# Two-layer token mixer: pooling plus attention, then spatial gating, two sequences

A Trainium2 kernel in Tile, and a series of changes to it. Each change is traced through the code, then its result is given.

The kernel runs two sequences, A and B, through an even layer (windowed pooling and multi-head attention) and an odd layer (a gated spatial mixer), splitting operands into high and low halves, mostly fp16, so that three matmul passes (two in `scores`) recover nearly fp32 products. Most SBUF buffers are views of one large tile, `arena`, whose offsets `make_plan` computes from spans noted in an earlier trace; small per-partition values live in `kept` and in one ring per role. Attention walks 16 units a call, for a pair of heads: `scores` fills PSUM and writes `Exp` weights, `split` runs one unit behind and transposes the halves into a `self.pt` tile, and `pv(g)` multiplies them with V. Projection work sits in `self.fillers` and is issued between units. The tile framework tracks every read and write of the shared tiles in traced order and emits the semaphore waits.

## The inputs

The reference program's inputs, by name, type and shape:

~~~text
x_prompt: float32 [1, 1024, 1024]
x_sample: float32 [1, 1024, 1024]
norm_e: float32 [1, 1024]
w_in_e: float32 [1, 1024, 2304]
pool_w: float32 [1, 4, 128, 128]
pool_scale: float32 [1, 512]
q_norm: float32 [1, 64]
k_norm: float32 [1, 64]
w_out_e: float32 [1, 1024, 1024]
norm_o: float32 [1, 1024]
w_in_o: float32 [1, 1024, 3072]
sgu_norm: float32 [1, 1024]
w_s: float32 [1, 8, 128, 128]
b_s: float32 [1, 8, 128]
w_out_o: float32 [1, 1024, 1024]
~~~

## The kernel

This version passes the check below.

~~~python
from collections import deque
from contextlib import ExitStack, contextmanager, nullcontext
import numpy as np
import concourse.bass as bass
import concourse.tile as tile
from concourse import bass_isa, mybir
from concourse._compat import with_exitstack
F32 = mybir.dt.float32
F32R = mybir.dt.float32r
F16 = mybir.dt.float16
BF16 = mybir.dt.bfloat16
I32 = mybir.dt.int32
AF = mybir.ActivationFunctionType
ALU = mybir.AluOpType
AX = mybir.AxisListType
PSUM = bass.MemoryType.PSUM
P = 128
L = 1024
D = 1024
NT = L // P
NK = D // P
HD = 64
EPS = 1e-6
WINDOWS = (2, 4, 8, 16)
PU, PZ, QC, KC, AZ = 0, 512, 1024, 1536, 1792
PAD = 8
W_PAD = L + 2 * PAD
RING = 96
ARENA = 186 * 1024
GRAIN = 512
class Arena:
    def __init__(self, nc, pool, plan=None):
        self.tile = pool.tile([P, ARENA // 4], F32, name="arena")
        self.nc, self.plan = nc, plan
        self.spans, self.held, self.now = [], {}, 0.0
    def get(self, shape, dtype, long=False):
        self.now += 1
        size = int(np.prod(shape[1:])) * mybir.dt.size(dtype)
        at = self.plan[len(self.spans)] if self.plan else 0
        t = self.tile[:, at // 4:(at + size) // 4]
        if dtype is not F32:
            t = t.bitcast(dtype)
        t = shaped(t, shape)
        self.held[id(t)] = (len(self.spans), t)
        self.spans.append([self.now, None, size, long])
        return t
    def free(self, *tiles):
        for t in tiles:
            n, _ = self.held.pop(id(t))
            self.now += 1
            self.spans[n][1] = self.now
    def finish(self):
        for s in self.spans:
            s[1] = self.now if s[1] is None else s[1]
def shaped(t, shape):
    if len(shape) == 2:
        return t
    names = [f"a{i}" for i in range(len(shape) - 1)]
    return t.rearrange(f"p ({' '.join(names)}) -> p {' '.join(names)}", **dict(zip(names[1:], shape[2:])))
def make_plan(spans):
    end = max(s[1] for s in spans)
    order = sorted(range(len(spans)), key=lambda i: (-(spans[i][2] >= 16384), -spans[i][3], -(spans[i][1] - spans[i][0]) * spans[i][2]))
    for _ in range(TRIES):
        plan, stuck = tried(spans, order, end)
        if stuck is None:
            return plan
        order.remove(stuck)
        order.insert(next((n for n, i in enumerate(order) if spans[i][2] < 16384), 0), stuck)
    raise MemoryError("no space")
def tried(spans, order, end):
    placed, plan = [], [None] * len(spans)
    for i in order:
        t0, t1, size, long = spans[i]
        g = -(-size // GRAIN) * GRAIN
        clash = sorted((at, at + n) for a, b, at, n in placed if a <= t1 and b >= t0)
        holes, last = [], 0
        for lo, hi in clash + [(ARENA, ARENA)]:
            if lo - last >= g:
                holes.append((last, lo))
            last = max(last, hi)
        if not holes:
            return None, i
        spots = set()
        for lo, hi in holes:
            spots |= {lo, hi - g}
            spots |= {at + n for _, _, at, n in placed if lo <= at + n <= hi - g}
        best = None
        for at in sorted(spots):
            near = [(t0 - b if b < t0 else a - t1) for a, b, o, n in placed if o < at + g and o + n > at]
            slack = min(near, default=end)
            score = (min(slack, end * SLACK) if not long else 0, -at)
            if best is None or score > best[0]:
                best = (score, at)
        plan[i] = best[1]
        placed.append((t0, t1, best[1], g))
    return plan, None
TRIES = 40
SLACK = 0.035
AHEAD = 6
class Weights:
    def __init__(self, k, order, ahead):
        self.k, self.noting, self.ahead = k, order is None, ahead
        self.order = order or []
        self.at = 0
        self.ready = deque()
        self.scale = {}
    def fill(self):
        while self.at < len(self.order):
            if self.ready and sum(r[0][2] for r in self.ready) + self.order[self.at][2] > self.ahead:
                return
            self.ready.append((self.order[self.at],) + self.make(*self.order[self.at]))
            self.at += 1
    def make(self, *block):
        with self.k.as_role("weights"):
            return self.made(*block)
    def made(self, name, col, n, turn):
        k, nc = self.k, self.k.nc
        src = k.w[name].rearrange("(kt p) n -> p kt n", p=P)[:, :, col:col + n]
        step = 1024 // n
        raws = []
        for i in range(0, NK, step):
            raw = k.get([P, step, n], F32)
            nc.sync.dma_start(out=raw, in_=src[:, i:i + step, :])
            raws.append(raw)
        if (name, col) not in self.scale:
            am = k.tiny([P, len(raws)])
            for i, raw in enumerate(raws):
                k.amax(am[:, i:i + 1], raw)
            self.scale[name, col] = k.scales(am, len(raws), 14, keep=f"{name}{col}")
        d, s = self.scale[name, col]
        if n == P:
            both = k.get([P, 2, NK, n], F16)
            tiles, halves = [both], [both[:, 0], both[:, 1]]
        else:
            tiles = halves = [k.get([P, NK, n], F16) for _ in range(2)]
        for i, raw in enumerate(raws):
            hi = halves[0][:, i * step:(i + 1) * step, :]
            lo = halves[1][:, i * step:(i + 1) * step, :]
            nc.scalar.activation(out=hi, in_=raw, func=AF.Copy, scale=s[:, 0:1])
            nc.vector.scalar_tensor_tensor(out=lo, in0=raw, scalar=s[:, 0:1], in1=hi, op0=ALU.mult, op1=ALU.subtract)
            k.free(raw)
        return (halves, tiles), d
    def take(self, name, col, n, turn):
        if self.noting:
            self.order.append((name, col, n, turn))
        if not self.ready:
            self.fill()
        key, (halves, self.k.blocks[id(halves)]), d = self.ready.popleft()
        assert key == (name, col, n, turn)
        return halves, d
class Ring:
    def __init__(self, k, n, shape, dtype):
        self.tiles = [k.get(shape, dtype, long=True) for _ in range(n)]
        self.at = 0
    def get(self):
        self.at += 1
        return self.tiles[(self.at - 1) % len(self.tiles)]
class State:
    def __init__(self, s):
        self.s = s
        self.qT, self.az, self.mix, self.y, self.done = {}, {}, {}, {}, set()
class Kernel:
    def __init__(self, ctx, tc, args, order, plan):
        self.nc, self.tc, self.order = tc.nc, tc, order
        self.__dict__.update(args)
        self.one = one = ctx.enter_context(tc.tile_pool(name="one", bufs=1))
        self.kept = one.tile([P, 640], F32, name="kept")
        self.kept_at = 0
        self.rings, self.role = {}, "misc"
        self.blocks = {}
        self.arena = Arena(tc.nc, one, plan)
        self.get, self.free = self.arena.get, self.arena.free
        self.diff = one.tile([P, 2, L], F32R, name="diff")
        self.pw = one.tile([P, 2, 4, P], F32R, name="pw")
        self.ps_s = ctx.enter_context(tc.tile_pool(name="ps_s", bufs=2, space=PSUM))
        self.ps_g = ctx.enter_context(tc.tile_pool(name="ps_g", bufs=3, space=PSUM))
        self.ps_o = ctx.enter_context(tc.tile_pool(name="ps_o", bufs=1, space=PSUM))
        dram = ctx.enter_context(tc.tile_pool(name="dram", bufs=1, space=bass.MemoryType.DRAM))
        self.x1 = [dram.tile([L, D], F32, name=f"x1_{s}") for s in range(2)]
        self.mixed = [dram.tile([8, P, L], F32, name=f"mixed_{s}") for s in range(2)]
        self.w = {"in_e": self.w_in_e, "out_e": self.w_out_e, "in_o": self.w_in_o, "out_o": self.w_out_o}
        self.fillers = deque()
        self.credit = 0
        self.turned = {}
    def tiny(self, shape, dtype=F32, keep=None):
        n = int(np.prod(shape[1:]))
        if keep:
            t = self.kept[:, self.kept_at:self.kept_at + n]
            self.kept_at += n
            assert self.kept_at <= self.kept.shape[1]
        else:
            if self.role not in self.rings:
                self.rings[self.role] = [self.one.tile([P, RING], F32, name="ring_" + self.role), 0]
            ring = self.rings[self.role]
            if ring[1] + n > RING:
                ring[1] = 0
            t = ring[0][:, ring[1]:ring[1] + n]
            ring[1] += n
        if dtype is not F32:
            t = t.bitcast(dtype)
        return shaped(t, shape)
    @contextmanager
    def as_role(self, role):
        old, self.role = self.role, role
        yield
        self.role = old
    def amax(self, out, in_):
        axis = {2: AX.X, 3: AX.XY, 4: AX.XYZ}[len(in_.shape)]
        self.nc.vector.tensor_reduce(out=out, in_=in_, axis=axis, op=ALU.max, apply_absolute_value=True)
    def scales(self, am, n, top, keep, across=True):
        return self.scales_end(self.scales_begin(am, n, across), top, keep, across)
    def scales_begin(self, am, n, across=True):
        nc = self.nc
        if n > 1:
            one = self.tiny([P, 1])
            nc.vector.tensor_reduce(out=one, in_=am[:, 0:n], axis=AX.X, op=ALU.max)
            am = one
        e = self.tiny([P, 1], I32)
        nc.vector.tensor_scalar(out=e, in0=am[:, 0:1].bitcast(I32), scalar1=0x7F800000, scalar2=None, op0=ALU.bitwise_and)
        e = e.bitcast(F32)
        if across:
            diag = self.diags[self.diag_at % len(self.diags)]
            self.diag_at += 1
            nc.vector.tensor_scalar(out=diag, in0=self.eye, scalar1=e[:, 0:1], scalar2=None, op0=ALU.mult)
            return diag
        return e
    def scales_end(self, e, top, keep, across=True):
        nc = self.nc
        if across:
            e = self.across(e)
        d = self.tiny([P, 1], keep="d_" + keep)
        nc.vector.tensor_scalar(out=d, in0=e, scalar1=2.0 ** -90, scalar2=2.0 ** -top, op0=ALU.max, op1=ALU.mult)
        s = self.tiny([P, 1], keep="s_" + keep)
        nc.vector.reciprocal(out=s, in_=d)
        return d, s
    def across(self, diag):
        nc = self.nc
        ps = self.bank()
        self.arena.now += P
        nc.tensor.matmul(out=ps[:, 0:P], lhsT=self.ones, rhs=diag, start=True, stop=True)
        m = self.tiny([P, 1])
        nc.vector.tensor_reduce(out=m, in_=ps[:, 0:P], axis=AX.X, op=ALU.max)
        return m
    def make_eye(self):
        nc = self.nc
        self.ones = self.one.tile([P, P], BF16, name="ones")
        nc.gpsimd.memset(self.ones, 1.0)
        self.eye = self.one.tile([P, P], BF16, name="eye")
        nc.gpsimd.affine_select(out=self.eye, in_=self.ones, pattern=[[-1, P]], base=0, channel_multiplier=1,
                                compare_op=ALU.is_equal, fill=0.0)
        self.diags = [self.one.tile([P, P], BF16, name=f"diag_{i}") for i in range(4)]
        self.diag_at = 0
    def product(self, a, b, by=1.0, tag=None):
        with self.as_role(tag or self.role):
            o = self.tiny([P, 1])
        self.nc.vector.tensor_scalar(out=o, in0=a, scalar1=b[:, 0:1], scalar2=by, op0=ALU.mult, op1=ALU.mult)
        return o
    def rstd(self, ss, n, count, by=None):
        nc = self.nc
        v, r = self.tiny([P, n]), self.tiny([P, n])
        nc.gpsimd.tensor_scalar(out=v, in0=ss, scalar1=1.0 / count, scalar2=EPS, op0=ALU.mult, op1=ALU.add)
        nc.gpsimd.tensor_tensor(out=r, in0=v, in1=self.minus_half[:, 0:n], op=ALU.pow)
        if by is not None:
            nc.gpsimd.tensor_tensor(out=r, in0=r, in1=by.broadcast_to([P, n]), op=ALU.mult)
        return r
    def replicated(self, row, n):
        t = self.get([P, n], F32, long=True)
        self.nc.sync.dma_start(out=t, in_=row.rearrange("(o n) -> o n", o=1).broadcast_to([P, n]))
        return t
    def gain(self, row, keep, top):
        cols = self.tiny([P, D // P])
        self.nc.sync.dma_start(out=cols, in_=row.rearrange("(p n) -> p n", p=P))
        am = self.tiny([P, 1])
        self.amax(am, cols)
        d, s = self.scales(am, 1, top, keep)
        return (self.replicated(row, D), s), d
    def fill(self, ns):
        self.credit += ns
        while self.fillers and self.credit > 0:
            cost, fn = self.fillers.popleft()
            fn()
            self.credit -= cost
    def drain(self):
        while self.fillers:
            self.fillers.popleft()[1]()
        self.credit = 0
    def behind(self, tt):
        t = self.turned.get(tt)
        return self.tc.issue_after(t.ins) if t else nullcontext()
    def norm(self, src, gain, hT, tt, early):
        nc = self.nc
        x = self.get([P, D], F32)
        with self.behind(tt - AHEAD if early else None):
            nc.sync.dma_start(out=x, in_=src[tt * P:tt * P + P, :])
        junk = self.get([P, D], F32)
        hl = junk.bitcast(F16).rearrange("p (a n) -> p a n", a=2)
        ss = self.tiny([P, 1])
        nc.scalar.activation(out=junk, in_=x, func=AF.Square, accum_out=ss)
        r = self.rstd(ss, 1, D, gain[1])
        nc.vector.scalar_tensor_tensor(out=x, in0=x, scalar=r[:, 0:1], in1=gain[0], op0=ALU.mult, op1=ALU.mult)
        nc.scalar.copy(out=hl[:, 0, :], in_=x)
        nc.vector.tensor_tensor(out=hl[:, 1, :], in0=x, in1=hl[:, 0, :], op=ALU.subtract)
        self.turned[tt] = nc.sync.dma_start_transpose(
            out=hT[tt // 4].rearrange("p a k n -> p (a k) n")[:, :, (tt % 4) * P:(tt % 4 + 1) * P],
            in_=hl.rearrange("p a n -> p (a n)"))
        self.free(x, junk)
    def norm_chunks(self, st, hT, src, gain, early):
        def chunk(tt):
            st.hT = hT
            if tt % 4 == 0:
                hT.append(self.get([P, 2, NK, 512], F16, long=True))
            with self.as_role("norm"):
                self.norm(src, gain(), hT, tt, early)
        return [(0, lambda tt=tt: chunk(tt)) for tt in range(NT)]
    PASSES = ((0, 0), (0, 1), (1, 0))
    def steps_feature(self, out, hl, hT, half):
        t = hT[half]
        return [(out, hl[a][:, kt, :], t[:, b, kt, :]) for kt in range(NK) for a, b in self.PASSES]
    def steps_token(self, out, hT, tt, hl):
        t, o = hT[tt // 4], (tt % 4) * P
        return [(out, t[:, a, kt, o:o + P], hl[b][:, kt, :]) for kt in range(NK) for a, b in self.PASSES]
    def mm(self, steps, first=True, last=True):
        n = len(steps)
        for i, (o, l, r) in enumerate(steps):
            self.arena.now += int(np.prod(r.shape[1:]))
            self.nc.tensor.matmul(out=o, lhsT=l, rhs=r, start=first and i == 0, stop=last and i == n - 1)
    def done_with(self, halves):
        self.free(*self.blocks.pop(id(halves)))
    def bank(self, pool=None):
        return (pool or self.ps_g).tile([P, 512], F32, name="bank")
    def consts_even(self):
        nc = self.nc
        self.rope = {}
        cs = self.get([P, 2, NT, HD], F32)
        nc.sync.dma_start(out=cs, in_=self.rope_cs)
        ds = []
        for name, row in (("k", self.k_norm), ("q", self.q_norm)):
            g = self.tiny([P, 2, HD], keep="gain_" + name)
            nc.sync.dma_start(out=g[:, 0, :], in_=row.rearrange("(o n) -> o n", o=1).broadcast_to([P, HD]))
            gv = g[:, 0, :].rearrange("p (h s i) -> p h s i", h=2, s=2)
            gw = g[:, 1, :].rearrange("p (h s i) -> p h s i", h=2, s=2)
            for s in range(2):
                nc.vector.tensor_copy(out=gw[:, :, s, :], in_=gv[:, :, 1 - s, :])
            am = self.tiny([P, 1])
            self.amax(am, g[:, 0, :])
            d, s = self.scales(am, 1, 11, "g" + name, across=False)
            nc.vector.tensor_scalar(out=g, in0=g, scalar1=s[:, 0:1], scalar2=None, op0=ALU.mult)
            t = self.get([P, 2, NT, HD], F32, long=True)
            for i in range(2):
                nc.gpsimd.tensor_tensor(out=t[:, i], in0=cs[:, i], in1=g[:, i:i + 1, :].broadcast_to([P, NT, HD]), op=ALU.mult)
            self.rope[name] = t
            ds.append(d)
        self.free(cs)
        self.s_scale = self.tiny([P, 1], keep="s_scale")
        nc.vector.tensor_scalar(out=self.s_scale, in0=ds[0], scalar1=ds[1][:, 0:1], scalar2=HD ** -0.5, op0=ALU.mult, op1=ALU.mult)
        self.s_neg = self.tiny([P, 1], keep="s_neg")
        nc.vector.tensor_scalar(out=self.s_neg, in0=self.s_scale, scalar1=-1.0, scalar2=None, op0=ALU.mult)
        raw = self.get([P, 4, P], F32)
        nc.sync.dma_start(out=raw, in_=self.pool_w.rearrange("g c d -> c g d"))
        nc.vector.tensor_copy(out=self.pw[:, 0], in_=raw)
        nc.vector.tensor_tensor(out=self.pw[:, 1], in0=raw, in1=self.pw[:, 0], op=ALU.subtract)
        self.free(raw)
        self.pscale = self.tiny([P, 4], keep="pscale")
        nc.sync.dma_start(out=self.pscale, in_=self.pool_scale.rearrange("(g p) -> p g", p=P))
        self.edge = self.tiny([P, 4, 2, 8], keep="edge")
        nc.sync.dma_start(out=self.edge, in_=self.edges)
        self.pt = Ring(self, 3, [P, 2, NT, 256], F16)
        self.pf = Ring(self, 2, [P, L], F32)
        self.phl = Ring(self, 4, [P, 2, L], F16)
    def rotated(self, *args):
        with self.as_role("rope"):
            self.rotate(*args)
    def rotate(self, x, table, hl, t0, dup):
        nc = self.nc
        both = self.get([P, 2, 4, 2, HD], F32)
        n, w = both[:, 0], both[:, 1]
        nc.scalar.activation(out=n, in_=x, func=AF.Square)
        ss = self.tiny([P, 8])
        nc.vector.tensor_reduce(out=ss, in_=n.rearrange("p t h d -> p (t h) d"), axis=AX.X, op=ALU.add)
        r = self.rstd(ss, 8, HD)
        nc.vector.tensor_tensor(out=n, in0=x, in1=r.rearrange("p (t h o) -> p t h o", h=2, o=1).broadcast_to([P, 4, 2, HD]), op=ALU.mult)
        c = table[:, 0, t0:t0 + 4, :].rearrange("p t (o d) -> p t o d", o=1).broadcast_to([P, 4, 2, HD])
        nc.vector.tensor_tensor(out=x, in0=n, in1=c, op=ALU.mult)
        for h in range(2):
            wv = w[:, :, h, :].rearrange("p t (a s i) -> p t a s i", a=2, s=2)
            nv = n[:, :, h, :].rearrange("p t (a s i) -> p t a s i", a=2, s=2)
            sv = table[:, 1, t0:t0 + 4, :].rearrange("p t (a s i) -> p t a s i", a=2, s=2)
            for s in range(2):
                nc.vector.tensor_tensor(out=wv[:, :, :, s, :], in0=nv[:, :, :, 1 - s, :], in1=sv[:, :, :, s, :], op=ALU.mult)
        nc.vector.tensor_tensor(out=n, in0=x, in1=w, op=ALU.add)
        if dup:
            nc.vector.tensor_copy(out=hl[:, :, :, 0, 0, :], in_=n)
            nc.vector.tensor_tensor(out=hl[:, :, :, 1, 0, :], in0=n, in1=hl[:, :, :, 0, 0, :], op=ALU.subtract)
            nc.scalar.copy(out=hl[:, :, :, :, 1, :], in_=hl[:, :, :, :, 0, :])
        else:
            nc.vector.tensor_copy(out=hl[:, :, :, 0, :], in_=n)
            nc.vector.tensor_tensor(out=hl[:, :, :, 1, :], in0=n, in1=hl[:, :, :, 0, :], op=ALU.subtract)
        self.free(both)
    def kv_chunks(self, st):
        nc = self.nc
        box = {}
        def chunk(t2):
            if t2 == 0:
                box["w"], d = self.wts.take("in_e", KC, 256, st.s)
                box["d"] = self.product(d, self.dh_e, tag="dkv")
                st.kT = self.get([P, NT, 2, 2, P], F16, long=True)
                box["x"] = self.get([P, NT, 2 * P], F32, long=True)
            ps = self.bank()
            for i in range(2):
                self.mm(self.steps_token(ps[:, i * 256:i * 256 + 256], st.hT, 2 * t2 + i, box["w"]))
            x = box["x"]
            nc.scalar.activation(out=x[:, 2 * t2:2 * t2 + 2, :], in_=ps.rearrange("p (t n) -> p t n", t=2), func=AF.Copy, scale=box["d"][:, 0:1])
            if t2 % 2 == 1:
                t0 = 2 * t2 - 2
                hl = self.get([P, 4, 2, 2, 2, HD], F16)
                self.rotated(x[:, t0:t0 + 4, 0:P].rearrange("p t (h d) -> p t h d", h=2), self.rope["k"], hl, t0, True)
                nc.sync.dma_start_transpose(
                    out=st.kT[:, t0:t0 + 4].rearrange("p t h a n -> p (t h a) n"),
                    in_=hl.rearrange("p t h a b d -> p (t h a b d)"))
                self.free(hl)
            if t2 == 3:
                self.done_with(box["w"])
                v = x[:, :, P:2 * P]
                am = self.tiny([P, 1])
                self.amax(am, v)
                box["v"], box["diag"] = v, self.scales_begin(am, 1)
            if t2 == 0:
                self.wts.fill()
        def halves():
                x, v = box["x"], box["v"]
                st.dv, sv = self.scales_end(box["diag"], 14, f"v{st.s}")
                st.v = self.get([P, 2, NT, P], F16, long=True)
                nc.vector.tensor_scalar(out=st.v[:, 0], in0=v, scalar1=sv[:, 0:1], scalar2=None, op0=ALU.mult)
                nc.vector.scalar_tensor_tensor(out=st.v[:, 1], in0=v, scalar=sv[:, 0:1], in1=st.v[:, 0], op0=ALU.mult, op1=ALU.subtract)
                self.free(x)
        return [(5300, lambda t2=t2: chunk(t2)) for t2 in range(4)] + [(0, halves)]
    def q_chunks(self, st, j):
        nc = self.nc
        box = {}
        def chunk(t2):
            if t2 == 0:
                box["w"], d = self.wts.take("in_e", QC + j * P, P, st.s)
                box["d"] = self.product(d, self.dh_e, tag="dq")
                st.qT[j] = self.get([P, NT, 2, P], F16)
            if t2 % 2 == 0:
                box["ps"] = self.bank()
            ps = box["ps"]
            for tt in (2 * t2, 2 * t2 + 1):
                self.mm(self.steps_token(ps[:, (tt % 4) * P:(tt % 4 + 1) * P], st.hT, tt, box["w"]))
            if t2 == 0:
                self.wts.fill()
            if t2 % 2 == 1:
                t0 = 2 * t2 - 2
                xh = self.get([P, 2, 4, 2, HD], F32)
                x = xh[:, 0]
                hl = xh[:, 1].rearrange("p t h d -> p (t h d)").bitcast(F16).rearrange("p (t h a d) -> p t h a d", t=4, h=2, a=2)
                nc.scalar.activation(out=x.rearrange("p t h d -> p (t h d)"), in_=ps, func=AF.Copy, scale=box["d"][:, 0:1])
                self.rotated(x, self.rope["q"], hl, t0, False)
                nc.sync.dma_start_transpose(
                    out=st.qT[j][:, t0:t0 + 4].rearrange("p t h n -> p (t h) n"),
                    in_=hl.rearrange("p t h a d -> p (t h a d)"))
                self.free(xh)
            if t2 == 3:
                self.done_with(box["w"])
                st.done.add(("q", j))
        return [(2700, lambda t2=t2: chunk(t2)) for t2 in range(4)]
    def feature_chunks(self, st, name, col, start, evac, finish):
        box = {}
        def chunk(half, part):
            if half == 0 and part == 0:
                box["w"], d = self.wts.take(name, col, P, st.s)
                start(d)
            if part == 0:
                box["ps"] = self.bank()
            steps = self.steps_feature(box["ps"], box["w"], st.hT, half)
            self.mm(steps[part * 12:part * 12 + 12], part == 0, part == 1)
            if half == 0 and part == 0:
                self.wts.fill()
            if part == 1:
                evac(box["ps"], half)
                if half == 1:
                    self.done_with(box["w"])
                    finish()
        return [(2600, lambda h=h, p=p: chunk(h, p)) for h in range(2) for p in range(2)]
    def silu_parts(self, box, name):
        nc = self.nc
        def start(d):
            box["d"] = self.product(d, self.dh_e, 0.5, tag="half" + name)
            box["t"] = self.get([P, L], F32)
        def evac(ps, half):
            t = box["t"][:, half * 512:half * 512 + 512]
            nc.scalar.activation(out=t, in_=ps, func=AF.Tanh, scale=box["d"][:, 0:1])
            nc.vector.scalar_tensor_tensor(out=t, in0=t, scalar=1.0, in1=ps, op0=ALU.add, op1=ALU.mult)
        return start, evac
    def az_chunks(self, st, j):
        box = st.az[j] = {}
        start, evac = self.silu_parts(box, "az")
        return self.feature_chunks(st, "in_e", AZ + j * P, start, evac, lambda: st.done.add(("az", j)))
    def pool_chunks(self, st, j):
        nc = self.nc
        box, zbox = {}, {}
        w = WINDOWS[j]
        def start(d):
            box["d"] = self.product(d, self.dh_e, tag="du")
            box["work"] = self.get([P, 3, W_PAD], F32)
            box["u"] = box["work"][:, 0]
            nc.gpsimd.memset(box["u"][:, 0:PAD], 0.0)
            nc.gpsimd.memset(box["u"][:, PAD + L:W_PAD], 0.0)
        def evac(ps, half):
            nc.scalar.activation(out=box["u"][:, PAD + half * 512:PAD + half * 512 + 512], in_=ps, func=AF.Copy, scale=box["d"][:, 0:1])
        def finish():
            u = box["u"]
            cur, lo, hi = u, 0, W_PAD
            for i in range(j + 1):
                a, b = (1, 0) if i == 0 else (1 << (i - 1), -(1 << (i - 1)))
                nxt = box["work"][:, 1 + i % 2]
                nlo, nhi = lo + a, hi + b
                nc.vector.tensor_tensor(out=nxt[:, nlo:nhi], in0=cur[:, nlo - a:nhi - a], in1=cur[:, nlo - b:nhi - b], op=ALU.add)
                cur, lo, hi = nxt, nlo, nhi
            h = w // 2
            nc.vector.tensor_tensor(out=cur[:, PAD:PAD + h], in0=cur[:, PAD:PAD + h], in1=self.edge[:, j, 0, 0:h], op=ALU.mult)
            if h > 1:
                e = PAD + L
                nc.vector.tensor_tensor(out=cur[:, e - h + 1:e], in0=cur[:, e - h + 1:e], in1=self.edge[:, j, 1, 0:h - 1], op=ALU.mult)
            df = cur[:, PAD:PAD + L]
            nc.vector.scalar_tensor_tensor(out=df, in0=df, scalar=1.0 / w, in1=u[:, PAD:PAD + L], op0=ALU.mult, op1=ALU.subtract)
            nc.scalar.copy(out=self.diff[:, 0, :], in_=df)
            nc.vector.tensor_tensor(out=self.diff[:, 1, :], in0=df, in1=self.diff[:, 0, :], op=ALU.subtract)
            self.free(box["work"])
        def mixed():
            sz = zbox["t"]
            sc = self.product(zbox["d"], self.pscale[:, j:j + 1])
            out = self.get([P, L], F32)
            for half in range(2):
                cols = slice(half * 512, half * 512 + 512)
                ps = self.bank()
                self.mm([(ps, self.pw[:, a, j, :], self.diff[:, b, cols]) for a, b in self.PASSES])
                nc.vector.scalar_tensor_tensor(out=out[:, cols], in0=ps, scalar=sc[:, 0:1], in1=sz[:, cols], op0=ALU.mult, op1=ALU.mult)
            self.free(sz)
            self.amax(st.mam[:, j:j + 1], out)
            nc.sync.dma_start(out=self.mixed[st.s][j], in_=out)
            self.free(out)
        zs, ze = self.silu_parts(zbox, "pz")
        return (self.feature_chunks(st, "in_e", PU + j * P, start, evac, finish)
                + self.feature_chunks(st, "in_e", PZ + j * P, zs, ze, lambda: None)
                + [(1300, mixed)])
    def mix_back(self, st):
        for j in range(7):
            st.mix[j] = self.get([P, L], F32, long=True)
            self.nc.sync.dma_start(out=st.mix[j], in_=self.mixed[st.s][j])
    def attention(self, st, j, rate):
        nc = self.nc
        while not {("q", j), ("az", j)} <= st.done:
            cost, fn = self.fillers.popleft()
            fn()
            self.credit -= cost
        kv = j // 2
        out = self.get([P, L], F32)
        sz = st.az[j]["t"]
        sc = self.product(st.az[j]["d"], st.dv, 2.0 ** -15, tag="so")
        pts = {}
        def scores(tt, h):
            ps = self.ps_s.tile([P, L], F32, name="ps_s")
            for half in range(2):
                for a in range(2):
                    self.arena.now += 512
                    nc.tensor.matmul(out=ps[:, half * 512:half * 512 + 512], lhsT=st.qT[j][:, tt, h, :],
                                     rhs=st.kT[:, 4 * half:4 * half + 4, kv, a, :], start=a == 0, stop=a == 1)
            m = self.tiny([P, 1])
            nb = self.tiny([P, 1])
            p = self.pf.get()
            ss = self.tiny([P, 1])
            nc.vector.tensor_reduce(out=m, in_=ps, axis=AX.X, op=ALU.max)
            nc.scalar.activation(out=nb, in_=m, func=AF.Copy, scale=self.s_neg[:, 0:1])
            nc.scalar.activation(out=p, in_=ps, func=AF.Exp, scale=self.s_scale[:, 0:1], bias=nb[:, 0:1], accum_out=ss)
            return p, ss
        def split(tt, h, p, ss):
            if tt % 2 == 0:
                pts[tt // 2, h] = self.pt.get()
            s2 = self.tiny([P, 1])
            nc.scalar.activation(out=s2, in_=ss, func=AF.Copy, scale=2.0 ** -15)
            r = self.tiny([P, 1])
            nc.vector.reciprocal(out=r, in_=s2)
            hl = self.phl.get()
            nc.scalar.activation(out=hl[:, 0, :], in_=p, func=AF.Copy, scale=r[:, 0:1])
            nc.vector.scalar_tensor_tensor(out=hl[:, 1, :], in0=p, scalar=r[:, 0:1], in1=hl[:, 0, :], op0=ALU.mult, op1=ALU.subtract)
            nc.sync.dma_start_transpose(
                out=pts[tt // 2, h].rearrange("p a t n -> p (a t) n")[:, :, (tt % 2) * P:(tt % 2 + 1) * P],
                in_=hl.rearrange("p a n -> p (a n)"))
        def pv(g):
            ps = self.bank(self.ps_o)[:, 0:256]
            n = 0
            for t in range(NT):
                for a, b in self.PASSES:
                    for h in range(2):
                        self.arena.now += 128
                        nc.tensor.matmul(out=ps[h * HD:h * HD + HD, :], lhsT=st.v[:, a, t, kv * HD:kv * HD + HD],
                                         rhs=pts[g, h][:, b, t, :], start=n < 2, stop=n >= 6 * NT - 2)
                        n += 1
            cols = slice(g * 256, g * 256 + 256)
            nc.vector.scalar_tensor_tensor(out=out[:, cols], in0=ps, scalar=sc[:, 0:1], in1=sz[:, cols], op0=ALU.mult, op1=ALU.mult)
        prev = None
        for g in range(NT // 2):
            for h in range(2):
                for tt in (2 * g, 2 * g + 1):
                    with self.as_role("attention"):
                        cur = (tt, h) + scores(tt, h)
                        if prev:
                            split(*prev)
                    prev = cur
                    self.fill(rate)
                    if g and h == 1 and tt % 2 == 0:
                        pv(g - 1)
        with self.as_role("attention"):
            split(*prev)
        self.fill(rate)
        pv(NT // 2 - 1)
        self.amax(st.mam[:, 4 + j:5 + j], out)
        if j < 3:
            nc.sync.dma_start(out=self.mixed[st.s][4 + j], in_=out)
            self.free(out)
        else:
            st.mix[7] = out
        self.free(sz, st.qT.pop(j))
    def split_chunks(self, tiles, am, keep):
        nc = self.nc
        parts = []
        def chunk(i):
            if i == 0:
                parts.extend([[], *self.scales(am, 8, 14, keep)])
            s = parts[2]
            t = tiles[i]
            hl = self.get([P, 2, L], F16, long=True)
            if i % 2:
                nc.vector.tensor_scalar(out=hl[:, 0, :], in0=t, scalar1=s[:, 0:1], scalar2=None, op0=ALU.mult)
            else:
                nc.scalar.activation(out=hl[:, 0, :], in_=t, func=AF.Copy, scale=s[:, 0:1])
            nc.vector.scalar_tensor_tensor(out=hl[:, 1, :], in0=t, scalar=s[:, 0:1], in1=hl[:, 0, :], op0=ALU.mult, op1=ALU.subtract)
            self.free(t)
            parts[0].append(hl)
        return parts, [(0, lambda i=i: chunk(i)) for i in range(8)]
    def out_chunks(self, name, *jobs):
        nc = self.nc
        box = {}
        def chunk(c, n, t2):
            (hls, dmix, _), res_src, dst = jobs[n]
            if n == 0 and t2 == 0:
                box["w"], box["dw"] = self.wts.take(name, c * 256, 256, 0)
            if t2 == 0:
                box["d"] = self.product(box["dw"], dmix, tag="dout")
            w = box["w"]
            rows = slice(t2 * 256, t2 * 256 + 256)
            res = self.get([P, 2, 256], F32)
            nc.sync.dma_start(out=res, in_=res_src[rows, c * 256:c * 256 + 256].rearrange("(t p) n -> p t n", p=P))
            ps = self.bank()
            for i in range(2):
                o = t2 * 256 + i * P
                self.mm([(ps[:, i * 256:i * 256 + 256], hls[kt][:, a, o:o + P], w[b][:, kt, :]) for kt in range(NK) for a, b in self.PASSES])
            if n == 0 and t2 == 0:
                self.wts.fill()
            nc.vector.scalar_tensor_tensor(out=res, in0=ps.rearrange("p (t n) -> p t n", t=2), scalar=box["d"][:, 0:1], in1=res, op0=ALU.mult, op1=ALU.add)
            nc.sync.dma_start(out=dst[rows, c * 256:c * 256 + 256].rearrange("(t p) n -> p t n", p=P), in_=res)
            self.free(res)
            if t2 == 3:
                if n == len(jobs) - 1:
                    self.done_with(w)
                if c == 3:
                    self.free(*hls)
        return [(5300, lambda c=c, n=n, t2=t2: chunk(c, n, t2)) for c in range(4) for n in range(len(jobs)) for t2 in range(4)]
    def consts_odd(self):
        nc = self.nc
        self.gain_s, self.dh_s = self.gain(self.sgu_norm, "gs", 9)
        self.bias_s = self.replicated(self.b_s.rearrange("h p -> (h p)"), L)
        raw = self.get([P, 8, P], F32)
        nc.sync.dma_start(out=raw, in_=self.w_s.rearrange("h p q -> p h q"))
        am = self.tiny([P, 1])
        self.amax(am, raw)
        self.ws = raw, self.scales_begin(am, 1)
    def consts_odd_end(self):
        nc = self.nc
        raw, diag = self.ws
        d, s = self.scales_end(diag, 14, "ws")
        hl = self.get([P, 2, 8, P], F16)
        nc.vector.tensor_scalar(out=hl[:, 0], in0=raw, scalar1=s[:, 0:1], scalar2=None, op0=ALU.mult)
        nc.vector.scalar_tensor_tensor(out=hl[:, 1], in0=raw, scalar=s[:, 0:1], in1=hl[:, 0], op0=ALU.mult, op1=ALU.subtract)
        self.wsT = self.get([P, 2, 8, P], F16, long=True)
        nc.sync.dma_start_transpose(out=self.wsT.rearrange("p a h n -> p (a h) n"), in_=hl.rearrange("p a h n -> p (a h n)"))
        self.free(raw, hl)
        self.d_sgu = self.tiny([P, 1], keep="d_sgu")
        nc.vector.tensor_scalar(out=self.d_sgu, in0=d, scalar1=self.dh_s[:, 0:1], scalar2=None, op0=ALU.mult)
    def vv_chunks(self, st, raw=False):
        nc = self.nc
        box = {}
        def chunk(c, t2):
            if t2 == 0:
                box["w"], d = self.wts.take("in_o", D + c * 256, 256, st.s)
                box["d"] = self.product(d, self.dh_o, tag="dvv")
                if c == 0:
                    st.gv, st.vn = [], []
            if c == 0:
                st.gv += [self.get([P, D], F32, long=True) for _ in range(2)]
            ps = self.bank()
            for i in range(2):
                self.mm(self.steps_token(ps[:, i * 256:i * 256 + 256], st.hT, 2 * t2 + i, box["w"]))
            if t2 == 0:
                self.wts.fill()
            gv = st.gv[2 * t2:2 * t2 + 2]
            for i in range(2):
                nc.scalar.activation(out=gv[i][:, c * 256:c * 256 + 256], in_=ps[:, i * 256:i * 256 + 256], func=AF.Copy if raw else AF.Gelu, scale=box["d"][:, 0:1])
            if c == 3:
                if raw:
                    for i in range(2):
                        nc.scalar.activation(out=gv[i], in_=gv[i], func=AF.Gelu)
                ss = self.tiny([P, 2])
                hls = [self.get([P, 2, D], F16, long=True) for _ in range(2)]
                st.vn += hls
                for i in range(2):
                    nc.scalar.activation(out=hls[i].rearrange("p a n -> p (a n)").bitcast(F32), in_=gv[i], func=AF.Square, accum_out=ss[:, i:i + 1])
                r = self.rstd(ss, 2, D, self.gain_s[1])
                for i in range(2):
                    nc.vector.scalar_tensor_tensor(out=gv[i], in0=gv[i], scalar=r[:, i:i + 1], in1=self.gain_s[0], op0=ALU.mult, op1=ALU.mult)
                    nc.scalar.copy(out=hls[i][:, 0, :], in_=gv[i])
                    nc.vector.tensor_tensor(out=hls[i][:, 1, :], in0=gv[i], in1=hls[i][:, 0, :], op=ALU.subtract)
                self.free(*gv)
            if t2 == 3:
                self.done_with(box["w"])
        return [(5300, lambda c=c, t2=t2: chunk(c, t2)) for c in range(4) for t2 in range(4)]
    def wide(self, st, col):
        w, d = self.wts.take("in_o", col, P, st.s)
        d = self.product(d, self.dh_o, tag="duz")
        ps = self.ps_s.tile([P, L], F32, name="ps_s")
        for half in range(2):
            self.mm(self.steps_feature(ps[:, half * 512:half * 512 + 512], w, st.hT, half))
            if half == 0:
                self.wts.fill()
        self.done_with(w)
        return ps, d
    def u_chunks(self, st, g):
        nc = self.nc
        def chunk():
            ps, d = self.wide(st, g * P)
            y = st.y[g] = self.get([P, L], F32, long=True)
            nc.scalar.activation(out=y, in_=ps, func=AF.Gelu, scale=d[:, 0:1])
            sv = self.get([P, L], F32)
            for half in range(2):
                po = self.bank()
                for i in range(4):
                    tt = half * 4 + i
                    self.mm([(po[:, i * P:i * P + P], st.vn[tt][:, a, g * P:g * P + P], self.wsT[:, b, g, :]) for a, b in self.PASSES])
                nc.vector.scalar_tensor_tensor(
                    out=sv[:, half * 512:half * 512 + 512].rearrange("p (t n) -> p t n", n=P),
                    in0=po.rearrange("p (t n) -> p t n", n=P), scalar=self.d_sgu[:, 0:1],
                    in1=self.bias_s[:, g * P:g * P + P].rearrange("p (o n) -> p o n", o=1).broadcast_to([P, 4, P]),
                    op0=ALU.mult, op1=ALU.add)
            nc.vector.tensor_tensor(out=y, in0=y, in1=sv, op=ALU.mult)
            self.free(sv)
            if g == 7:
                self.free(*st.vn)
        return [(11800, chunk)]
    def z_chunks(self, st, g):
        nc = self.nc
        def chunk():
            ps, d = self.wide(st, 2 * D + g * P)
            z = self.get([P, L], F32)
            nc.scalar.activation(out=z, in_=ps, func=AF.Silu, scale=d[:, 0:1])
            nc.vector.tensor_tensor(out=st.y[g], in0=st.y[g], in1=z, op=ALU.mult)
            self.free(z)
            self.amax(st.yam[:, g:g + 1], st.y[g])
            if g == 7:
                self.free(*st.hT)
        return [(10400, chunk)]
    def run(self):
        A, B = self.sts = [State(s) for s in range(2)]
        for st in self.sts:
            st.mam = self.tiny([P, 8], keep=f"mam{st.s}")
            st.yam = self.tiny([P, 8], keep=f"yam{st.s}")
        self.wts = Weights(self, self.order, 256)
        def spread(a, b):
            out, k = [], 0
            for i, c in enumerate(a):
                out.append(c)
                while k < len(b) and (k + 1) * len(a) <= (i + 1) * len(b):
                    out.append(b[k])
                    k += 1
            return out + b[k:]
        def qa(st, j):
            return self.q_chunks(st, j) + self.az_chunks(st, j)
        def pool(st, j):
            return self.pool_chunks(st, j)
        def let_go(*f):
            return [(0, lambda: self.free(*[t for x in f for t in x()]))]
        def go(chunks):
            self.fillers.extend(chunks)
            self.drain()
        self.make_eye()
        self.minus_half = self.tiny([P, 8], keep="minus_half")
        self.nc.gpsimd.memset(self.minus_half, -0.5)
        def consts():
            with self.behind(0):
                self.consts_even()
        ge, go_ = (lambda: self.gain_e), (lambda: self.gain_o)
        self.gain_e, self.dh_e = self.gain(self.norm_e, "ge", 9)
        hA, hB, hA2, hB2 = [], [], [], []
        norms = self.norm_chunks(A, hA, self.xs[0], ge, True)
        go(norms[:1])
        self.wts.fill()
        kv, q0, az0 = self.kv_chunks(A), self.q_chunks(A, 0), self.az_chunks(A, 0)
        go(norms[1:3] + kv[:1] + norms[3:4] + q0[:1] + norms[4:5] + [(0, consts)] + kv[1:2] + norms[5:6] + q0[1:2]
           + norms[6:] + az0[:2] + kv[2:4] + q0[2:] + kv[4:] + az0[2:])
        nB = self.norm_chunks(B, hB, self.xs[1], ge, False)
        kvB, q0B = self.kv_chunks(B), qa(B, 0)
        self.fillers.extend(
            qa(A, 1) + pool(A, 0) + pool(A, 1) + qa(A, 2) + pool(A, 2) + pool(A, 3) + spread(qa(A, 3), nB)
            + let_go(lambda: hA) + kvB[:4] + let_go(lambda: [self.rope["k"]]) + q0B[:4] + kvB[4:] + q0B[4:])
        for j in range(4):
            self.attention(A, j, 2950)
        self.drain()
        self.mix_back(A)
        self.free(self.gain_e[0])
        parts_A, split_A = self.split_chunks(A.mix, A.mam, "mixA")
        self.free(A.kT, A.v)
        def odd_start():
            self.gain_o, self.dh_o = self.gain(self.norm_o, "go", 9)
        nA = self.norm_chunks(A, hA2, self.x1[0], go_, False)
        vvA = self.vv_chunks(A, True)
        self.fillers.extend(
            spread(qa(B, 1), split_A) + pool(B, 0) + self.out_chunks("out_e", (parts_A, self.xs[0], self.x1[0])) + qa(B, 2) + pool(B, 1)
            + qa(B, 3) + let_go(lambda: [self.rope["q"]]) + [(0, odd_start)] + pool(B, 2) + spread(pool(B, 3), nA[:3]) + let_go(lambda: hB)
            + spread(vvA[:2], nA[3:]) + vvA[2:11])
        for j in range(4):
            self.attention(B, j, 4250)
        self.drain()
        self.mix_back(B)
        for ring in (self.pt, self.pf, self.phl):
            self.free(*ring.tiles)
        parts_B, split_B = self.split_chunks(B.mix, B.mam, "mixB")
        self.free(B.kT, B.v)
        self.consts_odd()
        go(vvA[11:13] + split_B + vvA[13:])
        go(self.out_chunks("out_e", (parts_B, self.xs[1], self.x1[1])))
        self.consts_odd_end()
        for g in range(8):
            go(self.u_chunks(A, g))
        nB = self.norm_chunks(B, hB2, self.x1[1], go_, False)
        for g in range(8):
            go(self.z_chunks(A, g) + nB[g:g + 1])
        y_A, split_A = self.split_chunks(A.y, A.yam, "yA")
        vvB = self.vv_chunks(B)
        go(vvB[:1] + split_A + vvB[1:])
        for g in range(8):
            go(self.u_chunks(B, g))
        for g in range(8):
            go(self.z_chunks(B, g))
        y_B, split_B = self.split_chunks(B.y, B.yam, "yB")
        out = self.out_chunks("out_o", (y_A, self.x1[0], self.outs[0]), (y_B, self.x1[1], self.outs[1]))
        go(out[:4] + split_B + out[4:])
@with_exitstack
def trunk_kernel(ctx: ExitStack, tc: tile.TileContext, args, order, plan):
    k = Kernel(ctx, tc, args, order, plan)
    k.run()
    k.arena.finish()
    return k.wts.order, k.arena.spans
def _rope_table():
    t = np.arange(L)
    inv = (1.0 / (np.float32(10000.0) ** (np.arange(16, dtype=np.float32) / np.float32(16)))).astype(np.float32)
    parts = [(p.astype(np.float32)[:, None] * inv[None, :]).astype(np.float32) for p in (t // 64, t % 64)]
    cos = np.concatenate([np.cos(a) for a in parts for _ in range(2)], axis=1)
    sin = np.concatenate([f * np.sin(a) for a in parts for f in (-1, 1)], axis=1)
    return np.ascontiguousarray(np.stack([cos, sin]).astype(np.float32).reshape(2, NT, P, HD).transpose(2, 0, 1, 3))
def _edge_table():
    e = np.ones((4, 2, 8), np.float32)
    for g, w in enumerate(WINDOWS):
        h = w // 2
        for t in range(h):
            e[g, 0, t] = w / (t + h)
        for i, t in enumerate(range(L - h + 1, L)):
            e[g, 1, i] = w / (L - t + h)
    return np.broadcast_to(e, (P, 4, 2, 8)).copy()
_INS = ['x_prompt', 'x_sample', 'norm_e', 'w_in_e', 'pool_w', 'pool_scale', 'q_norm', 'k_norm', 'w_out_e',
        'norm_o', 'w_in_o', 'sgu_norm', 'w_s', 'b_s', 'w_out_o']
class _Noted(Exception):
    pass
def _trace(shapes, order=None, plan=None):
    import concourse.bacc as _bacc
    nc = _bacc.Bacc("TRN2", target_bir_lowering=False, num_devices=1)
    args = {n: nc.dram_tensor("in_" + n, s, F32, kind="ExternalInput").ap() for n, s in shapes.items()}
    args["xs"] = [args.pop("x_prompt"), args.pop("x_sample")]
    args["outs"] = [nc.dram_tensor(f"out_{i}", (L, D), F32, kind="ExternalOutput").ap() for i in range(2)]
    noted = None
    try:
        with tile.TileContext(nc, schedule_with_timeline_sim=True) as tc:
            noted = trunk_kernel(tc, args, order, plan)
            if plan is None:
                raise _Noted
    except _Noted:
        pass
    return nc, noted
def _planned(shapes):
    order, _ = _trace(shapes)[1]
    return order, make_plan(_trace(shapes, order)[1][1])
def kernel(**inputs):
    from concourse.bass_utils import run_bass_kernel_spmd as _run
    arrays = {}
    for name in _INS:
        a = np.asarray(inputs[name])
        arrays[name] = np.ascontiguousarray(a.reshape(a.shape[1:]))
    arrays["rope_cs"] = _rope_table()
    arrays["edges"] = _edge_table()
    shapes = {n: a.shape for n, a in arrays.items()}
    nc, _ = _trace(shapes, *_planned(shapes))
    r = _run(nc, [{"in_" + n: a for n, a in arrays.items()}], core_ids=[0])
    return tuple(r.results[0][f"out_{i}"].reshape(1, L, D) for i in range(2))
~~~

## The check

Each version is built for the chip and then run in the instruction-level simulator with its race detector on. The run must end, and the outputs must be finite and agree with the reference within bounds. A version can fail by a data race (a PSUM bank conflict among them), a semaphore race, a deadlock, NaN or inf, wrong values, a read of memory that it has not written, or a refusal by the build. The simulator fills memory that was never written with NaN and refuses most reads of bytes that still belong to an earlier tile. Tile gives a tile its slot at its first write; tiles of one tag take their slots in the order in which the code first writes them, while other ready work may be reordered; a deadlock over slots is found when the kernel is built.

## Change 1, to the kernel above

~~~diff
--- before.py
+++ after.py
@@ -26,7 +26,7 @@
 PAD = 8
 W_PAD = L + 2 * PAD
 RING = 96
-ARENA = 186 * 1024
+ARENA = 201 * 1024
 GRAIN = 512
 class Arena:
     def __init__(self, nc, pool, plan=None):
@@ -181,6 +181,7 @@
         self.w = {"in_e": self.w_in_e, "out_e": self.w_out_e, "in_o": self.w_in_o, "out_o": self.w_out_o}
         self.fillers = deque()
         self.credit = 0
+        self.unit, self.owed, self.owed_split = 0, deque(), lambda: None
         self.turned = {}
     def tiny(self, shape, dtype=F32, keep=None):
         n = int(np.prod(shape[1:]))
@@ -364,8 +365,8 @@
         nc.sync.dma_start(out=self.pscale, in_=self.pool_scale.rearrange("(g p) -> p g", p=P))
         self.edge = self.tiny([P, 4, 2, 8], keep="edge")
         nc.sync.dma_start(out=self.edge, in_=self.edges)
-        self.pt = Ring(self, 3, [P, 2, NT, 256], F16)
-        self.pf = Ring(self, 2, [P, L], F32)
+        self.pt = Ring(self, 4, [P, 2, NT, 256], F16)
+        self.pf = Ring(self, 3, [P, L], F32)
         self.phl = Ring(self, 4, [P, 2, L], F16)
     def rotated(self, *args):
         with self.as_role("rope"):
@@ -599,29 +600,36 @@
                         n += 1
             cols = slice(g * 256, g * 256 + 256)
             nc.vector.scalar_tensor_tensor(out=out[:, cols], in0=ps, scalar=sc[:, 0:1], in1=sz[:, cols], op0=ALU.mult, op1=ALU.mult)
-        prev = None
+        def finish():
+            self.amax(st.mam[:, 4 + j:5 + j], out)
+            if j < 3:
+                nc.sync.dma_start(out=self.mixed[st.s][4 + j], in_=out)
+                self.free(out)
+            else:
+                st.mix[7] = out
+            self.free(sz)
         for g in range(NT // 2):
             for h in range(2):
                 for tt in (2 * g, 2 * g + 1):
                     with self.as_role("attention"):
                         cur = (tt, h) + scores(tt, h)
-                        if prev:
-                            split(*prev)
-                    prev = cur
+                        self.owed_split()
+                    self.owed_split = lambda cur=cur: split(*cur)
                     self.fill(rate)
-                    if g and h == 1 and tt % 2 == 0:
-                        pv(g - 1)
+                    self.unit += 1
+                    self.pay(self.unit)
+            self.owed.append((self.unit + 4, lambda g=g: pv(g)))
+        self.owed.append((self.unit + 4, finish))
+        self.free(st.qT.pop(j))
+    def pay(self, unit):
+        while self.owed and self.owed[0][0] <= unit:
+            self.owed.popleft()[1]()
+    def settle(self, rate):
         with self.as_role("attention"):
-            split(*prev)
+            self.owed_split()
+        self.owed_split = lambda: None
         self.fill(rate)
-        pv(NT // 2 - 1)
-        self.amax(st.mam[:, 4 + j:5 + j], out)
-        if j < 3:
-            nc.sync.dma_start(out=self.mixed[st.s][4 + j], in_=out)
-            self.free(out)
-        else:
-            st.mix[7] = out
-        self.free(sz, st.qT.pop(j))
+        self.pay(self.unit + 4)
     def split_chunks(self, tiles, am, keep):
         nc = self.nc
         parts = []
@@ -815,20 +823,24 @@
         for j in range(4):
             self.attention(A, j, 2950)
         self.drain()
-        self.mix_back(A)
         self.free(self.gain_e[0])
         parts_A, split_A = self.split_chunks(A.mix, A.mam, "mixA")
-        self.free(A.kT, A.v)
+        qaB, pB0 = qa(B, 1), pool(B, 0)
+        def end_A():
+            assert 7 in A.mix
+            self.mix_back(A)
+            self.free(A.kT, A.v)
         def odd_start():
             self.gain_o, self.dh_o = self.gain(self.norm_o, "go", 9)
         nA = self.norm_chunks(A, hA2, self.x1[0], go_, False)
         vvA = self.vv_chunks(A, True)
         self.fillers.extend(
-            spread(qa(B, 1), split_A) + pool(B, 0) + self.out_chunks("out_e", (parts_A, self.xs[0], self.x1[0])) + qa(B, 2) + pool(B, 1)
+            qaB + pB0[:2] + [(0, end_A)] + spread(pB0[2:], split_A) + self.out_chunks("out_e", (parts_A, self.xs[0], self.x1[0])) + qa(B, 2) + pool(B, 1)
             + qa(B, 3) + let_go(lambda: [self.rope["q"]]) + [(0, odd_start)] + pool(B, 2) + spread(pool(B, 3), nA[:3]) + let_go(lambda: hB)
             + spread(vvA[:2], nA[3:]) + vvA[2:11])
         for j in range(4):
             self.attention(B, j, 4250)
+        self.settle(4250)
         self.drain()
         self.mix_back(B)
         for ring in (self.pt, self.pf, self.phl):
~~~

This enlarges `ARENA` to 201 KiB, adds one tile each to `self.pt` and `self.pf`, and carries each `attention` call's last split, `pv` and `finish` into later units through `self.owed_split` and `self.owed`. Two things are to be checked: whether `arena` and the other tiles of pool `one` fit together in an SBUF partition beside the DMA scratch, and whether each `pts[g, h]` tile stays unreused until `pv(g)` reads it.

`Arena` declares its tile as `[P, ARENA // 4]` in F32, which is 201 × 1024 = 205824 bytes of each partition; the added ring tiles are spans inside it. Pool `one` has `bufs=1` and also holds `kept` (2560), `diff` (8192), `pw` (4096), and `ones`, `eye` and four `diag_` tiles (6 × 256 = 1536). `tiny` opens a 384-byte ring for each of 14 roles: `misc`, `weights`, `norm`, `rope`, `attention` and nine `product` tags, 5376 bytes. The sum is 227584 bytes, or 222.25 KiB. The Trainium skill's SBUF page gives 224 KiB active less 16 KiB of DMA-descriptor scratch, 208 KiB. The pool is 14.25 KiB too large.

`pv(g)` is owed at `self.unit + 4`. By then the ring has handed out `pts[g, 0]`, `pts[g, 1]`, `pts[g + 1, 0]` and `pts[g + 1, 1]`, four fetches from four tiles, so that place holds. The pool still cannot be laid out, and the build stops there.

Verdict: the build refuses it.

Result: the version was refused by the build.

~~~text
ValueError: Not enough space for pool "one" with 222.25 kb per partition, max_allocated=0 in MemoryType.SB. There was 207.8740234375 kb per partition left
  Pool allocated at kernel.py:166
  line 922, in kernel: nc, _ = _trace(shapes, *_planned(shapes))
  line 911, in _planned: order, _ = _trace(shapes)[1]
  line 904, in _trace: noted = trunk_kernel(tc, args, order, plan)
~~~

## Change 2, to the kernel above

~~~diff
--- before.py
+++ after.py
@@ -571,7 +571,7 @@
             p = self.pf.get()
             ss = self.tiny([P, 1])
             nc.vector.tensor_reduce(out=m, in_=ps, axis=AX.X, op=ALU.max)
-            nc.scalar.activation(out=nb, in_=m, func=AF.Copy, scale=self.s_neg[:, 0:1])
+            nc.vector.tensor_scalar(out=nb, in0=m, scalar1=self.s_neg[:, 0:1], scalar2=None, op0=ALU.mult)
             nc.scalar.activation(out=p, in_=ps, func=AF.Exp, scale=self.s_scale[:, 0:1], bias=nb[:, 0:1], accum_out=ss)
             return p, ss
         def split(tt, h, p, ss):
~~~

This computes `nb`, the negated and scaled row maximum, with a VectorE `tensor_scalar` by `self.s_neg` instead of a ScalarE Copy activation. Two things are to be checked: whether the VectorE read of `m` is ordered after the `tensor_reduce` that writes it on the same engine, and whether the `Exp` activation on ScalarE waits for `nb` and receives the same per-partition bias.

`m` is written by `nc.vector.tensor_reduce(out=m, in_=ps, axis=AX.X, op=ALU.max)` and read by the new `tensor_scalar`, the next VectorE instruction in the code. The Trainium skill's VectorE page says that the pipeline flush does not make such a read safe and that a semaphore does. Both touch one column of `ring_attention`, so the framework records a read after a write and emits the wait. `m`, `nb`, `ss`, `s2` and `r` take five of 96 columns a unit; a column comes round 19 units later, and its last read is at most one unit after its write.

`nb` now crosses engines: VectorE writes it and ScalarE reads it through `bias=nb[:, 0:1]`. That is also a tracked read after a write, so `Exp` waits. The Copy formed `scale * in` with no bias, one fp32 product; `ALU.mult` by `self.s_neg[:, 0:1]` forms the same product per partition. All operands are F32 `[P, 1]` starting at partition 0, and `Exp` still receives minus the scaled row maximum.

Verdict: it passes the check.

Result: the version passed the check.

## Change 3, to the kernel above

~~~diff
--- before.py
+++ after.py
@@ -26,7 +26,7 @@
 PAD = 8
 W_PAD = L + 2 * PAD
 RING = 96
-ARENA = 186 * 1024
+ARENA = 201 * 1024
 GRAIN = 512
 class Arena:
     def __init__(self, nc, pool, plan=None):
@@ -181,6 +181,7 @@
         self.w = {"in_e": self.w_in_e, "out_e": self.w_out_e, "in_o": self.w_in_o, "out_o": self.w_out_o}
         self.fillers = deque()
         self.credit = 0
+        self.unit, self.owed, self.owed_split = 0, deque(), lambda: None
         self.turned = {}
     def tiny(self, shape, dtype=F32, keep=None):
         n = int(np.prod(shape[1:]))
@@ -599,29 +600,36 @@
                         n += 1
             cols = slice(g * 256, g * 256 + 256)
             nc.vector.scalar_tensor_tensor(out=out[:, cols], in0=ps, scalar=sc[:, 0:1], in1=sz[:, cols], op0=ALU.mult, op1=ALU.mult)
-        prev = None
+        def finish():
+            self.amax(st.mam[:, 4 + j:5 + j], out)
+            if j < 3:
+                nc.sync.dma_start(out=self.mixed[st.s][4 + j], in_=out)
+                self.free(out)
+            else:
+                st.mix[7] = out
+            self.free(sz)
         for g in range(NT // 2):
             for h in range(2):
                 for tt in (2 * g, 2 * g + 1):
                     with self.as_role("attention"):
                         cur = (tt, h) + scores(tt, h)
-                        if prev:
-                            split(*prev)
-                    prev = cur
+                        self.owed_split()
+                    self.owed_split = lambda cur=cur: split(*cur)
                     self.fill(rate)
-                    if g and h == 1 and tt % 2 == 0:
-                        pv(g - 1)
+                    self.unit += 1
+                    self.pay(self.unit)
+            self.owed.append((self.unit + 4, lambda g=g: pv(g)))
+        self.owed.append((self.unit + 4, finish))
+        self.free(st.qT.pop(j))
+    def pay(self, unit):
+        while self.owed and self.owed[0][0] <= unit:
+            self.owed.popleft()[1]()
+    def settle(self, rate):
         with self.as_role("attention"):
-            split(*prev)
+            self.owed_split()
+        self.owed_split = lambda: None
         self.fill(rate)
-        pv(NT // 2 - 1)
-        self.amax(st.mam[:, 4 + j:5 + j], out)
-        if j < 3:
-            nc.sync.dma_start(out=self.mixed[st.s][4 + j], in_=out)
-            self.free(out)
-        else:
-            st.mix[7] = out
-        self.free(sz, st.qT.pop(j))
+        self.pay(self.unit + 4)
     def split_chunks(self, tiles, am, keep):
         nc = self.nc
         parts = []
@@ -815,20 +823,24 @@
         for j in range(4):
             self.attention(A, j, 2950)
         self.drain()
-        self.mix_back(A)
         self.free(self.gain_e[0])
         parts_A, split_A = self.split_chunks(A.mix, A.mam, "mixA")
-        self.free(A.kT, A.v)
+        qaB, pB0 = qa(B, 1), pool(B, 0)
+        def end_A():
+            assert 7 in A.mix
+            self.mix_back(A)
+            self.free(A.kT, A.v)
         def odd_start():
             self.gain_o, self.dh_o = self.gain(self.norm_o, "go", 9)
         nA = self.norm_chunks(A, hA2, self.x1[0], go_, False)
         vvA = self.vv_chunks(A, True)
         self.fillers.extend(
-            spread(qa(B, 1), split_A) + pool(B, 0) + self.out_chunks("out_e", (parts_A, self.xs[0], self.x1[0])) + qa(B, 2) + pool(B, 1)
+            qaB + pB0[:2] + [(0, end_A)] + spread(pB0[2:], split_A) + self.out_chunks("out_e", (parts_A, self.xs[0], self.x1[0])) + qa(B, 2) + pool(B, 1)
             + qa(B, 3) + let_go(lambda: [self.rope["q"]]) + [(0, odd_start)] + pool(B, 2) + spread(pool(B, 3), nA[:3]) + let_go(lambda: hB)
             + spread(vvA[:2], nA[3:]) + vvA[2:11])
         for j in range(4):
             self.attention(B, j, 4250)
+        self.settle(4250)
         self.drain()
         self.mix_back(B)
         for ring in (self.pt, self.pf, self.phl):
@@ -882,7 +894,7 @@
     pass
 def _trace(shapes, order=None, plan=None):
     import concourse.bacc as _bacc
-    nc = _bacc.Bacc("TRN2", target_bir_lowering=False, num_devices=1)
+    nc = _bacc.Bacc("TRN2", target_bir_lowering=False, num_devices=1, dynamic_dma_scratch_size=1024)
     args = {n: nc.dram_tensor("in_" + n, s, F32, kind="ExternalInput").ap() for n, s in shapes.items()}
     args["xs"] = [args.pop("x_prompt"), args.pop("x_sample")]
     args["outs"] = [nc.dram_tensor(f"out_{i}", (L, D), F32, kind="ExternalOutput").ap() for i in range(2)]
~~~

This enlarges `ARENA` to 201 KiB, sets `dynamic_dma_scratch_size=1024`, and defers each `attention` call's last split, `pv` and `finish` through `self.owed_split` and `self.owed`, keeping ring sizes. Two things are to be checked: whether the three tiles of `self.pt` keep every `pts[g, h]` intact until the deferred `pv(g)` reads it, and whether the reduced scratch leaves room for `arena` and serves every DMA issued.

`self.pt = Ring(self, 3, [P, 2, NT, 256], F16)` hands out tiles by `(self.at - 1) % len(self.tiles)`. Each split comes one unit late, so the first call fetches `pts[0, 0]` in unit 2, `pts[0, 1]` in unit 4, `pts[1, 0]` in unit 6 and `pts[1, 1]` in unit 8. `pv(0)` is owed at unit 4 + 4 = 8, and `self.pay(self.unit)` stands after that unit's `self.owed_split()`. The fourth fetch returns the first tile, and the split of `tt` 2, `h` 1 transposes into its columns 0 to 127. Only then is `pv(0)` traced, so its matmuls are ordered after the overwrite: `h` 0 gets weights of other queries and of `h` 1. Fetches 2g and 2g + 3 share a tile wherever both are made.

Pool `one` needs 201 + 21.25 = 222.25 KiB, and 224 KiB less 1 KiB of scratch is 223. Every DMA is issued on `nc.sync`; the Trainium skill's DMA page says HWDGE has no SBUF descriptor ring. That place holds. The attention outputs are wrong with no race.

Verdict: it gives wrong values.

Result: the version gave wrong values.

~~~text
output 0 (1, 1024, 1024): relative error 1.589e-01 (under 2e-2 is asked for); farthest at (0, 622, 898): 18.782901763916016 for -125.4141616821289
output 1 (1, 1024, 1024): relative error 1.521e-01 (under 2e-2 is asked for); farthest at (0, 563, 625): 108.64086151123047 for -39.017784118652344
~~~

## Change 4, to the kernel above

~~~diff
--- before.py
+++ after.py
@@ -26,7 +26,7 @@
 PAD = 8
 W_PAD = L + 2 * PAD
 RING = 96
-ARENA = 186 * 1024
+ARENA = 201 * 1024
 GRAIN = 512
 class Arena:
     def __init__(self, nc, pool, plan=None):
~~~

This raises the constant `ARENA` from 186 KiB to 201 KiB per partition and leaves the rest of the kernel as it is. Two things are to be checked: whether `arena`, together with `kept`, `diff`, `pw`, the `ring_` tiles and the constants of pool `one`, fits the SBUF left beside the DMA scratch, and whether `make_plan` gives simultaneously live spans disjoint offsets in the larger range.

`self.tile = pool.tile([P, ARENA // 4], F32, name="arena")` takes 201 × 1024 = 205824 bytes of each partition. Pool `one`, with `bufs=1`, adds `kept` at 640 × 4 = 2560, `diff` at 2 × 1024 × 4 = 8192, `pw` at 2 × 4 × 128 × 4 = 4096, and six BF16 tiles (`ones`, `eye`, four `diag_`) at 256 each, 1536. The `ring_` tiles are 96 × 4 = 384 bytes; `as_role` and the `product` tags name 13 roles beside `misc`, so 14 rings cost 5376. In all that is 227584 bytes, 222.25 KiB. The Trainium skill's SBUF page leaves 224 − 16 = 208 KiB beside the DMA-descriptor scratch. The pool overruns it by 14.25 KiB.

In `tried`, `clash` collects every placed span with `a <= t1 and b >= t0`, and an offset is taken only from holes between those and `ARENA`, so live spans would be disjoint. That code is not reached: `_planned` first calls `_trace(shapes)`, which already declares the full-size tile, and the build refuses the pool.

Verdict: the build refuses it.

Result: the version was refused by the build.

~~~text
ValueError: Not enough space for pool "one" with 222.25 kb per partition, max_allocated=0 in MemoryType.SB. There was 207.8740234375 kb per partition left
  Pool allocated at kernel.py:166
  line 910, in kernel: nc, _ = _trace(shapes, *_planned(shapes))
  line 899, in _planned: order, _ = _trace(shapes)[1]
  line 892, in _trace: noted = trunk_kernel(tc, args, order, plan)
~~~
